# A change to a kernel

A Trainium2 kernel in raw Bass. Each change is traced through the code before it is run; then its result is given, and at the end why.

## The inputs

From the reference program:

~~~python
D_MODEL = 1024
BATCH = 1
SEQ = 512
DEPTH = 2
GRID_W = 64
CTX_LEN = 256
N_AB = (DEPTH + 1) // 2
N_C = DEPTH // 2
A_HEADS = 8
A_KV_HEADS = 2
A_HEAD_DIM = 64
A_WIDTH = A_HEADS * A_HEAD_DIM
A_KV_WIDTH = A_KV_HEADS * A_HEAD_DIM
WINDOW = 128
Q_BLOCK = WINDOW
ROPE_BASE = 10000.0
B_WIDTH = D_MODEL // 2
CONV_W = 3
AB_IN_WIDTH = 2 * A_WIDTH + 2 * A_KV_WIDTH + 4 * B_WIDTH
AB_OUT_WIDTH = A_WIDTH + B_WIDTH
C_HEADS = 8
C_KEY_DIM = 128
C_VAL_DIM = D_MODEL // C_HEADS
C_F_WIDTH = C_HEADS * C_KEY_DIM
C_I_WIDTH = C_HEADS * C_VAL_DIM
C_IN_WIDTH = 3 * C_F_WIDTH + 2 * C_I_WIDTH
CHUNK = 32
DEEPNORM_ALPHA = (2 * DEPTH) ** 0.25
DEEPNORM_BETA = (8 * DEPTH) ** -0.25
LN_EPS = 1e-5
RMS_EPS = 1e-6
N_EVEN = (DEPTH + 1) // 2
N_ODD = DEPTH // 2
HEAD_DIM = 64
ATT_HEADS = D_MODEL // (2 * HEAD_DIM)
ATT_WIDTH = ATT_HEADS * HEAD_DIM
ROPE_DIM = HEAD_DIM // 4
ROPE_THETA = 500000.0
DILATED_BRANCHES = ((128, 1), (512, 4), (2048, 16))
ATT_BLOCK = 128
NEG_INF = -1e30
def setup_inputs(seed=0):
    out = dict(first_inputs(seed))
    for name, value in second_inputs(seed + 1).items():
        if name != "x":
            out[name + "_2"] = value
    return out
def setup_inputs(seed=0):
    import zlib
    import numpy as np
    out = dict(_drawn_inputs(seed))
    spreads = {}
    factors = {'ctx': 3.771,
     'sink_ab': 64.0,
     'gnorm_c': 6.724,
     's5_a_re_2': 200.0,
     'rg_conv_b_2': 3.287,
     'rg_b_r_2': 62.602,
     'rg_b_i_2': 26.327,
     's5_a_im_2': 30.32,
     's5_log_dt_2': 36.08,
     's5_b_re_2': 42.248,
     's5_b_im_2': 40.176,
     's5_c_re_2': 41.632,
     's5_c_im_2': 40.872}
    for name, (base, spread) in spreads.items():
        noise = np.random.default_rng([zlib.crc32(name.encode()), seed]).standard_normal(out[name].shape)
        drawn = base * np.exp(spread * noise) if base else spread * noise
        out[name] = __import__('jax').numpy.asarray(drawn.astype(out[name].dtype))
    for name, factor in factors.items():
        out[name] = (out[name] * factor).astype(out[name].dtype)
    return out
~~~

## The kernel

This version passes the check below. Parts that the changes do not touch are left out, as marked.

~~~python
from contextlib import ExitStack
import numpy as np
import concourse.bass as bass
from concourse import mybir
F32 = mybir.dt.float32
U32 = mybir.dt.uint32
I32 = mybir.dt.int32
ALU = mybir.AluOpType
ACT = mybir.ActivationFunctionType
AX = mybir.AxisListType
P = 128
D = 1024
KD = D // P
L = 512
LC = 256
TL = L // P
TC = LC // P
LT = L + LC
HEADS = 8
# ... lines 20 to 27 left out
WC = 256
WSLOTS = 3
HH = 2
# ... lines 31 to 99 left out
def program(nc, a, out, stop=99):
    lay, tw = table_layout()
    ctx = ExitStack()
    with ctx:
        sems = {}
        def sem(name):
            if name not in sems:
                sems[name] = ctx.enter_context(nc.semaphore(name))
            return sems[name]
# ... lines 109 to 115 left out
        def view(at, *dims, name="part"):
            made_views[0] += 1
            t = nc.alloc_sbuf_tensor_at(f"{name}{made_views[0]}", [P, *dims], F32, offset=base + 4 * at)
            return t[(slice(None),) * (1 + len(dims))]
# ... lines 120 to 124 left out
        VEC = view(take_words(256), 256, name="vectors")
        MOD = view(take_words(96), 2, 24, 2, name="mods")
        SC = view(take_words(16), KD, 2, name="silu_cond")
        SM = view(take_words(512), 512, name="small")
# ... lines 129 to 135 left out
        HT = view(ht_at, KD, LT, name="acts")
# ... lines 137 to 170 left out
        HZ, HT_, HK, HP = hg
# ... lines 172 to 185 left out
        STEPS = [(hb, d) for hb in range(HEADS // HH) for d in range(2)]
        products = {}
        def c_slots(st):
            hb, d = STEPS[st]
            units = [("z", st + 1, part) for part in range(3)] if st + 1 < len(STEPS) else []
# ... lines 191 to 292 left out
            return sem("products_filled"), products[unit] + 1
        def product_emptied(unit):
            return sem("products_emptied"), products[unit] + 1
# ... lines 296 to 302 left out
        V_C, V_CC, V_BADA, V_CONV, V_NPRE, V_NFFN = 0, 8, 16, 64, 76, 92
# ... lines 304 to 358 left out
        NT_ATT = {"A": TL + TC, "E": TL}
# ... lines 360 to 366 left out
        def _(pe):
# ... lines 368 to 419 left out
            def split_f(name, pieces, eng, ctx_on, xh, xl, by="a", ready=None):
                hi, lo = split_chunk(name, pieces, by=by)
                for part, t0, n in ((".lat", 0, L), (".ctx", L, LC))[:2 if ctx_on else 1]:
                    ps = take(name + part, eng)
                    for m in range(2):
                        ms, o = slice(m * P, (m + 1) * P), ps[:, m * n:(m + 1) * n]
# ... lines 426 to 433 left out
            def split_t(name, wt, c0, tiles, eng, yh, yl, w_hi=W_HI, ready=None):
                hi, lo = split_chunk(name, cols(wt, c0), KD, w_hi)
                for gi, g in enumerate([g for g in (range(0, 4), range(4, 6)) if g.start < tiles]):
                    ps = take(f"{name}.t{gi}", eng)
                    for j, t in enumerate(g):
                        o, ts = ps[:, j * WC:(j + 1) * WC], slice(t * P, (t + 1) * P)
# ... lines 440 to 582 left out
            def y_product(o, t, hi, lo):
                ts = slice(t * P, (t + 1) * P)
# ... lines 585 to 600 left out
            def between(unit):
# ... lines 602 to 615 left out
                ms = slice(m * P, (m + 1) * P)
# ... lines 617 to 658 left out
                    pe.wait_ge(sem("products_emptied"), n - 1)
# ... lines 660 to 675 left out
                last.then_inc(sem("products_filled"), 1)
                if part == C_PARTS[kind] - 1:
                    released.append((sem("products_filled"), n + 1))
            def levels(st, i):
                d = STEPS[st][1]
                pe.wait_ge(sem("hg_w"), 7 * st + i + 1)
# ... lines 682 to 701 left out
            for st, (hb, d) in enumerate(STEPS):
                b, q = st % 2, hb % 2
                K_, Q_, I_ = HK[b], HQ[q], HI[q]
# ... lines 705 to 709 left out
                pe.wait_ge(sem("hg_k"), st + 1)
                pe.wait_ge(*product_emptied(("q", hb, 1)))
# ... lines 712 to 718 left out
                for part, chs in enumerate((seq[0:4], seq[4:5])):
                    ps = take(f"kt{st}.{part}", "a")
                    for j, ch in enumerate(chs):
                        for h in range(HH):
                            o = (HH * j + h) * P
                            last = pe.transpose(ps[:, o:o + P], HZ[b][:, h, ch * P:(ch + 1) * P], IDENT)
# ... lines 725 to 729 left out
                pe.wait_ge(*product_emptied(("i", hb, 2)))
# ... lines 731 to 746 left out
                for j in range(2, 6):
                    for h in range(HH):
                        o = seq[j] * WC + h * P
                        last = pe.matmul(ps[:, o:o + P], HT_[b][:, h, seq[j] * P:(seq[j] + 1) * P], HS[:, j - 1, h, :],
# ... lines 751 to 886 left out
            def ffn(l, n):
# ... lines 888 to 892 left out
                for what, half, c in ffn_steps():
# ... lines 894 to 904 left out
                    for ci, kt in enumerate(DOWN[half]):
# ... lines 906 to 908 left out
                        for t in range(TL):
                            o = pair[t // 2][:, t % 2 * 512:(t % 2 + 1) * 512]
                            ts = slice(t * P, (t + 1) * P)
# ... lines 912 to 945 left out
            for c in range(4):
                hi, lo = split_chunk(f"om{c}", cols(a["od_w_out_2"][0], c * WC))
                ps = take(f"om{c}.t0", "a")
                for k in range(KD):
                    if c == 0:
                        pe.wait_ge(sem("rg_out_lo"), k + 1)
                    for t in range(TL):
                        o, ts = ps[:, t * WC:(t + 1) * WC], slice(t * P, (t + 1) * P)
# ... lines 954 to 982 left out
        def _(act):
            ch_ = Chain(act, "act_chain")
            link = ch_.link
            def pair(label, dst, c, ctx_, func=ACT.Copy):
                n, t0 = (LC, L) if ctx_ else (L, 0)
                act.wait_ge(*fill_of(label))
                act.activation(dst[:, 2 * c:2 * c + 2, t0:t0 + n], bank(label)[:, 0:2 * n].rearrange("p (m t) -> p m t", m=2),
                               func).then_inc(emptied["a"], 1)
            def hi_upto(name):
                while made["a"] <= split_no[name]:
# ... lines 993 to 1000 left out
                    act.activation(w_hi[:, 0:kt, :], WR[:, slot, 0:kt, :], ACT.Copy).then_inc(done, 1)
            def bcast_row(dst, src):
                return act.dma_start(dst, src.partition_broadcast(P))
# ... lines 1004 to 1011 left out
            for t in range(6):
                act.wait_ge(*fill_of(f"h0.{t}"))
                act.activation(HT[:, :, t * P:(t + 1) * P], bank(f"h0.{t}")[:, :].rearrange("p (k c) -> p k c", k=KD),
                               ACT.Copy).then_inc(emptied["a"], 1)
            def mod_row_copy(l, j):
# ... lines 1017 to 1019 left out
                act.activation(MR[0:2, j % 2, :], bank(f"mr{l}.{j}")[0:2, 0:WC], ACT.Copy).then_inc(emptied["a"], 1)
            def mod_columns(l, j):
                act.wait_ge(*fill_of(f"mod{l}.{j}"))
                for m in range(2):
                    g = 24 * l + 2 * j + m
                    ins = act.activation(MOD[:, l, 2 * j + m, :], bank(f"mod{l}.{j}")[:, 2 * m:2 * m + 2], ACT.Identity,
                                         bias=VEC[:, V_BADA + g:V_BADA + g + 1])
# ... lines 1027 to 1033 left out
            def gate_tables():
                for j in range(2):
                    act.wait_ge(*fill_of(f"gate0.{j}"))
                    ps = bank(f"gate0.{j}")
                    act.activation(GT[:, j, :], ps[:, :], ACT.Copy).then_inc(emptied["a"], 1)
# ... lines 1039 to 1042 left out
            for i in range(2 * KD):
                t0, t1 = ((0, L), (L, LT))[i // KD]
                act.wait_ge(sem("h0_made"), i + 1)
                act.activation(H_HI[:, i % KD, t0:t1], HT[:, i % KD, t0:t1], ACT.Copy).then_inc(sem("h_hi"), 1)
# ... lines 1047 to 1067 left out
            act.activation(AVT[:, :, :], ring[units["vtok"][0] % 3][:, 0:6 * P].rearrange("p (t c) -> p t c", t=6), ACT.Copy).then_inc(emptied["a"], 1)
# ... lines 1069 to 1071 left out
            def attention(kind, PB, PT, scale, sink, between, fill=None):
                n = NT_ATT[kind] * HEADS
                for what, i in att_events(n, FILLS[kind]):
# ... lines 1075 to 1077 left out
                    elif what == "scores":
# ... lines 1079 to 1088 left out
                        ins = act.activation(PB[:, i % 2, 0:nb * P], ps[:, 0:nb * P], ACT.Exp,
                                             bias=SM[:, col:col + 1], scale=scale,
                                             accum_out=SM[:, col + 8:col + 9])
                        ins.then_inc(emptied["a"], 1)
                        if h == HEADS - 1 and sink:
                            act.wait_ge(sem(f"{kind}_sinkarg"), qt + 1)
                            s0 = 64 + 8 * (qt % 2)
                            act.activation(SM[:, s0:s0 + 8], SM[:, s0:s0 + 8], ACT.Exp).then_inc(sem(f"{kind}_sink"), 1)
                    elif what == "turn" and i % 2 == 0:
# ... lines 1098 to 1102 left out
                        act.activation(PT[:, i % 2, 0:nb * P], ps[:, 0:nb * P], ACT.Copy).then_inc(emptied["a"], 1)
            def y_hi(qt):
                ts = slice(qt * P, (qt + 1) * P)
                act.wait_ge(sem("conv"), 8)
                act.wait_ge(*read_of(f"Ao{qt}"))
                act.activation(Y_HI[:, :, ts], AY[:, :, ts], ACT.Copy).then_inc(sem("y_hi"), 1)
            names = [f"{nm}{c}" for nm, _ in AB_BETWEEN for c in range(2)]
            def woven(unit):
                if unit[0] == "mod":
                    if unit[1]:
                        mod_columns(1, unit[1] - 1)
                    mod_row_copy(1, unit[1])
                    if unit[1] == MOD_FIRST - 1:
                        hi_upto("y0.0")
                elif unit[0] == "y":
                    if unit[1:] == (0, 0):
                        mod_columns(1, MOD_FIRST - 1)
                    if unit[2] == 0:
                        hi_upto(f"y0.{unit[1] + 1}" if unit[1] < 3 else "yc0.0")
                elif unit[2:] == (0, 0) and unit[:2] != ("cg", 1):
                    hi_upto(names[names.index(f"{unit[0]}{unit[1]}") + 1])
            attention("A", APB, APT, 0.125, True, lambda i: y_hi(i - 36) if 36 <= i < 40 else None, woven)
            for qt in range(4, 6):
                y_hi(qt)
            for unit in Y_AFTER:
                woven(unit)
            hi_upto("yc0.3")
            def ln_root(k, t0, t1):
                act.wait_ge(sem("ln_var"), k)
                act.activation(SM[:, 96 + t0:96 + t1], SM[:, 96 + t0:96 + t1], ACT.Sqrt).then_inc(sem("ln_root"), 1)
            ln_root(1, 0, 4)
            ln_root(2, 4, 6)
            mod_run(1, MOD_FIRST, 12)
            for t in (1, 3, 5):
                act.wait_ge(*fill_of(f"h1.{t}"))
                j = 0 if t < TL else 1
                for k in range(KD):
                    ins = act.activation(HT[:, k, t * P:(t + 1) * P], bank(f"h1.{t}")[:, k * P:(k + 1) * P], ACT.Identity,
                                         bias=MOD[:, 1, k, j:j + 1], scale=MOD[:, 1, 8 + k, j:j + 1])
                ins.then_inc(emptied["a"], 1)
            if stop <= 1:
                return
            bcast_row(GN, a["gnorm_c"][0]).then_inc(sem("gn_in"), 16)
            act.wait_ge(*fill_of("gate1.0"))
            ps = bank("gate1.0")
            act.activation(GT[:, 0, :], ps[:, :], ACT.Copy).then_inc(emptied["a"], 1)
            def take_product(unit):
                kind, k, part = unit
                act.wait_ge(*product_filled(unit))
                ps = product_bank(unit)
                two = ps[:, :].rearrange("p (t c) -> p t c", t=2)
                if kind == "z" and part < 2:
                    ins = act.activation(HZ[k % 2][:, part, 0:L], ps[:, 0:L], ACT.Copy)
                elif kind == "z":
                    ins = act.activation(HZ[k % 2][:, :, L:LT], two, ACT.Copy)
                elif kind == "q":
                    ins = act.activation(HQ[k % 2][:, part, :], ps[:, 0:L], ACT.Silu)
                elif kind == "i":
                    ins = act.activation(HI[k % 2][:, 2 * part:2 * part + 2, :], two, ACT.Copy)
                else:
                    ins = act.activation(CG[:, 2 * part:2 * part + 2, k * WC:(k + 1) * WC], two, ACT.Silu)
                ins.then_inc(sem("products_emptied"), 1)
            DEC = [SM[:, 128 + 12 * b:140 + 12 * b] for b in range(2)]
            def log1p_exp(st):
                t = HT_[st % 2]
# ... lines 1168 to 1192 stand in the diff
            level_exp(0)
            level_exp(1)
            for st, (hb, d) in enumerate(STEPS):
                more = st + 1 < len(STEPS)
                slots = c_slots(st)
                def between(i):
                    if slots[i]:
                        take_product(slots[i])
                if st:
                    act.wait_ge(*fill_of(f"su{st - 1}.1"))
                for part, n in enumerate((4 * HH, HH)):
                    act.wait_ge(*fill_of(f"kt{st}.{part}"))
                    act.activation(HKT[part][:, :, :], bank(f"kt{st}.{part}")[:, 0:n * P].rearrange("p (h c) -> p h c", h=n),
                                   ACT.Copy).then_inc(emptied["a"], 1)
                level_exp(7 * st + 2)
                between(0)
                level_exp(7 * st + 3)
                between(1)
# ... lines 1211 to 1221 stand in the diff
                    state_factors(st + 1)
                between(5)
                if more:
                    level_exp(7 * st + 7)
                    level_exp(7 * st + 8)
                between(6)
                between(7)
            act.wait_ge(sem("c_ms"), 1)
            act.activation(SM[:, 160:192], SM[:, 160:192], ACT.Sqrt).then_inc(sem("c_root"), 1)
            act.dma_start(SM[32:48, 240:242], a["s5_log_dt_2"][0].rearrange("(j g) -> j g", g=2)).then_inc(sem("s5_dt_in"), 16)
            act.dma_start(SROW[0:16, :], a["s5_a_re_2"][0].rearrange("(j g) p -> j (g p)", g=2)).then_inc(sem("s5_rows_in"), 16)
            act.dma_start(SROW[16:32, :], a["s5_a_im_2"][0].rearrange("(j g) p -> j (g p)", g=2)).then_inc(sem("s5_rows_in"), 16)
            for s in range(CH):
                act.dma_start(SROW[48:64, 32 * s:32 * s + 32], a["s5_d_2"][0].rearrange("(j g) c -> j (g c)", g=2)).then_inc(sem("s5_rows_in"), 16)
            for k, nm in enumerate(("re", "im")):
                act.dma_start(SCRAW[k], a[f"s5_c_{nm}_2"][0].rearrange("(i g) c p -> (g c) i p", i=4)).then_inc(sem("s5_c_in"), 16)
                act.dma_start(SBRAW[k], a[f"s5_b_{nm}_2"][0].rearrange("(j g) p c -> (g p) j c", g=2)).then_inc(sem("s5_b_in"), 16)
            bcast_row(BC[:, 0, :], a["ln_g"][1]).then_inc(sem("bc_in"), 16)
            bcast_row(BC[:, 1, :], a["ln_b"][1]).then_inc(sem("bc_in"), 16)
            hi_upto("y1.1")
            for t in range(4):
                act.wait_ge(*fill_of(f"cy{t}"))
                ps = bank(f"cy{t}")
                ts = slice(t * P, (t + 1) * P)
                act.activation(HT[:, :, ts], ps[:, :].rearrange("p (k c) -> p k c", k=KD), ACT.Copy).then_inc(emptied["a"], 1)
                act.wait_ge(*read_of(f"cy{t}"))
                act.activation(C_HI[:, :, ts], HT[:, :, ts], ACT.Copy).then_inc(sem("cy_hi"), 1)
            pr = lambda k: SPR[:, k, :]
            act.wait_ge(*read_of("s5rows"))
            act.activation(pr(2), pr(2), ACT.Exp).then_inc(sem("s5_dt"), 1)
            act.wait_ge(sem("s5_ang"), 1)
            act.activation(pr(5), pr(3), ACT.Exp)
            act.activation(pr(2), pr(3), ACT.Exp, scale=float(CH))
            act.activation(pr(6), pr(6), ACT.Sin)
            act.activation(pr(7), pr(7), ACT.Sin).then_inc(sem("s5_sc"), 1)
            hi_upto("y1.3")
            ln_root(3, 0, 4)
            if stop <= 2:
                return
            def row_stats(name, at, ready=None, lo=0, hi=D, col=200):
                src, junk = at
                for t in range(TL):
                    if ready:
                        act.wait_ge(sem(ready), t + 1)
                    ins = act.activation(junk[:, t, lo:hi], src[:, t, lo:hi], ACT.Square, accum_out=SM[:, col + t:col + t + 1])
                ins.then_inc(sem(name), 1)
            def root(name, n):
                act.wait_ge(sem(name + "_ms"), n)
                act.activation(SM[:, 200:204], SM[:, 200:204], ACT.Sqrt).then_inc(sem(name + "_root"), 1)
            def pre_norm(n, ready, dst):
                row_stats("rms_sum", (X, dst), ready)
                root("rms", 2 * n - 1)
                act.wait_ge(sem("rms_inv"), 2 * n - 1)
                for t in range(TL):
                    act.activation(dst[:, t, :], X[:, t, :], ACT.Copy, scale=SM[:, 200 + t:201 + t]).then_inc(sem("xn_ready"), 1)
            def post_norm(n, name, dst, junk, ahead):
                for c in range(4):
                    act.wait_ge(*fill_of(f"{name}{c}.t0"))
                    ps = bank(f"{name}{c}.t0")
                    ins = act.activation(dst[:, :, c * WC:(c + 1) * WC], ps[:, :].rearrange("p (t c) -> p t c", t=4), ACT.Copy)
# ... lines 1282 to 1284 left out
                    if c >= 2:
                        act.wait_ge(*read_of(f"{name}{c}.t0"))
                        row_stats("rms_part" if c == 2 else "rms_sum", (dst, junk), None, 3 * WC * (c - 2), WC * (c + 1), 204 if c == 2 else 200)
# ... lines 1288 to 1291 left out
            def s5_weights(k):
                act.wait_ge(*fill_of(f"sw{k}1"))
                act.activation(SWT[k][:, 8:16, :], bank(f"sw{k}1")[:, :].rearrange("p (j c) -> p j c", j=8),
                               ACT.Copy).then_inc(emptied["a"], 1)
# ... lines 1296 to 1300 left out
            for c in range(2):
                act.wait_ge(*fill_of(f"eu{c}"))
                act.activation(U_TOK[:, 8 * c:8 * c + 8, :, :].rearrange("p j s c -> p s j c"),
                               bank(f"eu{c}")[:, :].rearrange("p (s j c) -> p s j c", s=CH, j=8), ACT.Copy).then_inc(emptied["a"], 1)
            for k in range(2):
                s5_weights(k)
            for k in range(2):
                act.activation(SBR4[k][:, :, :, :], SBB[k].unsqueeze(2).to_broadcast([P, PAIRS, CH, SC_]),
                               ACT.Copy).then_inc(sem("s5_rep"), 1)
# ... lines 1310 to 1316 left out
            for c in range(2):
                act.wait_ge(*fill_of(f"ev{c}.t0"))
                ps = bank(f"ev{c}.t0")
                act.activation(EV[:, :, c * WC:(c + 1) * WC], ps[:, :].rearrange("p (t c) -> p t c", t=4), ACT.Copy).then_inc(emptied["a"], 1)
# ... lines 1321 to 1323 left out
            def glu(unit):
                c = unit[1]
                act.wait_ge(*fill_of(f"glu{c}"))
                act.activation(EU[:, 2 * c:2 * c + 2, :], bank(f"glu{c}")[:, :].rearrange("p (m t) -> p m t", m=2),
                               ACT.Sigmoid).then_inc(emptied["a"], 1)
# ... lines 1329 to 1332 left out
            for t in range(TL):
                ts = slice(t * P, (t + 1) * P)
                act.wait_ge(*read_of(f"Eo{t}"))
                act.activation(E_HI[:, :, ts], EY[:, :, ts], ACT.Copy).then_inc(sem("ey_hi"), 1)
# ... lines 1337 to 1339 left out
            def x_hi_parts(index):
                for t in range(TL):
                    ts = slice(t * P, (t + 1) * P)
                    act.wait_ge(*read_of(f"n{index + 2}.{t}"))
                    act.activation(X_HI[:, :, ts], NT[:, :, ts], ACT.Copy).then_inc(sem("x_hi"), 1)
            def ffn(l, n, ready):
                pre_norm(n, ready, FX)
                x_hi_parts(2 * l)
                for step, (what, half, c) in enumerate(ffn_steps()):
                    if what == "pair":
# ... lines 1350 to 1356 left out
                        act.activation(F_HI[c - HALVES[half][0]][:, :, :], FSG[:, q % 2], ACT.Copy).then_inc(sem("f_hi"), 1)
                    else:
                        if half == 0:
                            for g in range(2):
                                act.wait_ge(*fill_of(f"fm{l}0{c}.{g}"))
                                act.activation(FX[:, 2 * g:2 * g + 2, c * 512:(c + 1) * 512],
                                               bank(f"fm{l}0{c}.{g}")[:, :].rearrange("p (t c) -> p t c", t=2), ACT.Copy).then_inc(emptied["a"], 1)
# ... lines 1364 to 1376 left out
            link(act.activation(SM[:, 216:224], SM[:, 216:224], ACT.Exp, scale=-1.0))
            act.activation(SM[:, 216:224], SM[:, 216:224], ACT.Ln, bias=ONES[:, 0:1]).then_inc(sem("lam_ln"), 1)
            pair("rz0.lat", RZG, 0, 0, ACT.Gelu_apprx_tanh)
            for nm, dst, v0 in (("r", RA, V_BR), ("i", RGI, V_BI)):
                for h in range(4):
                    act.wait_ge(*fill_of(f"rg{nm}{h}"))
                    ps = bank(f"rg{nm}{h}")
                    for m in range(2):
                        t = 2 * h + m
                        last = act.activation(dst[:, t, :], ps[:, m * L:(m + 1) * L], ACT.Sigmoid, bias=VEC[:, v0 + t:v0 + t + 1])
# ... lines 1387 to 1392 left out
            for t in range(8):
                link(act.activation(RTH[:, t, :], RA[:, t, :], ACT.Tanh, scale=SM[:, 224 + t:225 + t]))
                act.activation(RA[:, t, :], RA[:, t, :], ACT.Exp, scale=SM[:, 232 + t:233 + t]).then_inc(sem("rg_a"), 1)
# ... lines 1396 to 1404 left out
            for t in range(8):
                act.wait_ge(sem("rg_out"), t + 1)
                act.activation(R_HI[:, t, :], RM[:, t, :], ACT.Copy).then_inc(sem("rg_out_hi"), 1)
# ... lines 1408 to 1412 left out
        def _(dve):
            ch_ = Chain(dve, "dve_chain")
            link = ch_.link
            def gate_diag(l, n):
                for j in range(n):
                    if j:
                        dve.wait_ge(*fill_of(f"gate{l}.{j - 1}"))
                    dve.tensor_tensor(DG[:, :, :], IDENT.unsqueeze(1).to_broadcast([P, KD, P]),
                                      MOD[:, l, 16:24, j].unsqueeze(2).to_broadcast([P, KD, P]),
# ... lines 1422 to 1431 left out
            def join_part(label, c, t0, nt, tmp):
                dve.wait_ge(*fill_of(label))
                gate = GT[:, 0 if t0 < TL else 1, c * WC:(c + 1) * WC].unsqueeze(1).to_broadcast([P, nt, WC])
# ... lines 1435 to 1439 left out
            def join_gated(name, tiles, tmp, between):
                for c in range(4):
                    for g, t0, nt in ((0, 0, 4), (1, 4, 2)):
# ... lines 1443 to 1446 left out
                        gate = GT[:, g, c * WC:(c + 1) * WC].unsqueeze(1).to_broadcast([P, nt, WC])
# ... lines 1448 to 1453 left out
            def layer_norm(k, name, t0, t1, bc_count, between=None):
# ... lines 1455 to 1465 left out
                for t in range(t0, t1):
                    link(dve.scalar_tensor_tensor(out=X[:, t, :], in0=X[:, t, :], scalar=SM[:, 104 + 2 * t:105 + 2 * t],
                                                  in1=BC[:, 0, :], op0=ALU.subtract, op1=ALU.mult))
# ... lines 1469 to 1499 left out
            cosb = lambda n: tab("cos_ax").unsqueeze(1).to_broadcast([P, n, L])
            sinb = lambda n: tab("sin_ax").unsqueeze(1).to_broadcast([P, n, L])
# ... lines 1502 to 1563 left out
            def attention(kind, PT, OT, scale, sink, finish, between, fill=None):
                n = NT_ATT[kind] * HEADS
                for what, i in att_events(n, FILLS[kind]):
# ... lines 1567 to 1569 left out
                    elif what == "scores":
# ... lines 1571 to 1584 left out
                        ins = dve.tensor_scalar(SM[:, col:col + 1], SM[:, 80:81], -scale,
# ... lines 1586 to 1599 left out
                    elif what == "finish":
# ... lines 1601 to 1614 left out
                        dve.tensor_tensor(OT[:, qt % 2, :].rearrange("p (h c) -> p h c", h=HEADS),
                                          obank[qt % 2][:, :].rearrange("p (h c) -> p h c", h=HEADS),
                                          SM[:, 82:90].unsqueeze(2).to_broadcast([P, HEADS, DH]),
# ... lines 1618 to 1637 left out
            DEC = [SM[:, 128 + 12 * b:140 + 12 * b].rearrange("p (h c) -> p h c", h=HH) for b in range(2)]
            PL = [SM[:, 352 + 12 * b:364 + 12 * b].rearrange("p (h c) -> p h c", h=HH) for b in range(2)]
            def abs_z(st):
                z = HZ[st % 2]
                dve.wait_ge(*product_emptied(("z", st, 2)))
                dve.scalar_tensor_tensor(out=HT_[st % 2][:, :, :], in0=z[:, :, :], scalar=-1.0, in1=z[:, :, :],
                                         op0=ALU.mult, op1=ALU.max).then_inc(sem("hg_abs"), 1)
            def log_f_and_sums(st):
                b = st % 2
                dve.wait_ge(sem("hg_ln"), st + 1)
                dve.scalar_tensor_tensor(out=HT_[b][:, :, :], in0=HZ[b][:, :, :], scalar=0.0, in1=HT_[b][:, :, :],
                                         op0=ALU.min, op1=ALU.subtract).then_inc(sem("hg_lf"), 1)
                dve.wait_ge(sem("hg_lf"), st + 1)
                for h in range(HH):
                    dve.tensor_tensor_scan(HP[b][:, h, 0:L], tab("chunk"), HT_[b][:, h, 0:L], 0.0, ALU.mult, ALU.add)
                    last = dve.tensor_tensor_scan(HP[b][:, h, L:LT], tab("chunk", 0, LC), HT_[b][:, h, L:LT], 0.0, ALU.mult, ALU.add)
                link(last)
                link(dve.tensor_copy(PL[b], HP[b][:, :, :].rearrange("p h (c t) -> p h c t", t=P)[:, :, :, P - 1]))
                dve.tensor_copy(DEC[b], PL[b]).then_inc(sem("hg_sums"), 1)
            def state_operands(st):
                b, q = st % 2, STEPS[st][0] % 2
                dve.wait_ge(sem("hg_k"), st + 1)
                dve.wait_ge(sem("hg_exps"), st + 1)
                dve.tensor_tensor(HZ[b][:, :, :], HZ[b][:, :, :], HK[b][:, :, :], ALU.mult).then_inc(sem("hg_ks"), 1)
                dve.wait_ge(*product_emptied(("q", STEPS[st][0], 1)))
                dve.tensor_tensor(HT_[b][:, :, 0:L], HT_[b][:, :, 0:L], HQ[q][:, :, :], ALU.mult).then_inc(sem("hg_qi"), 1)
            def level_operand(g):
                st, li = divmod(g, 7)
                hb, d = STEPS[st]
                dve.wait_ge(sem("hg_wexp"), g + 1)
                w4 = HW[g % 2][:, :, :].rearrange("p g (b s h) -> p g b s h", s=2, h=LEVELS[li])
                for side in range(2):
                    f = (HK[st % 2] if side == d else HQ[hb % 2])[:, :, 0:L]
                    f4 = f.rearrange("p g (b s h) -> p g b s h", s=2, h=LEVELS[li])
                    last = dve.tensor_tensor(w4[:, :, :, side, :], w4[:, :, :, side, :], f4[:, :, :, side, :], ALU.mult)
                last.then_inc(sem("hg_w"), 1)
            def diagonal(st):
                hb, d = STEPS[st]
                dve.wait_ge(*fill_of(f"dg{st}"))
                src = bank(f"dg{st}")[:, :].rearrange("p (j c) -> p j c", j=TL * HH)
                idb = IDENT.unsqueeze(1).to_broadcast([P, TL * HH, P])
# ... lines 1679 to 1686 left out
            def level_scores(st, i):
                hb, d = STEPS[st]
# ... lines 1689 to 1692 left out
                m = m.rearrange("p (b h) -> p b h", h=h2).unsqueeze(1).to_broadcast([P, TL * HH, nb, h2])
# ... lines 1694 to 1697 left out
            def states(st):
                b, seq = st % 2, hg_seq(STEPS[st][1])
                for part, js in enumerate((range(0, 4), range(4, 5))):
# ... lines 1701 to 1703 left out
                    for j in js:
# ... lines 1705 to 1708 left out
                        for h in range(HH):
                            ins = dve.scalar_tensor_tensor(out=HS[:, j, h, :], in0=HS[:, j - 1, h, :], scalar=DEC[b][:, h, seq[j]:seq[j] + 1],
# ... lines 1711 to 1716 left out
            def across(st):
                hb, d = STEPS[st]
# ... lines 1719 to 1738 left out
            for st, (hb, d) in enumerate(STEPS):
                more = st + 1 < len(STEPS)
# ... lines 1741 to 1752 left out
                if more:
# ... lines 1754 to 1756 left out
                if more:
# ... lines 1758 to 1762 left out
                if more:
# ... lines 1764 to 1770 left out
            dve.wait_ge(*product_emptied(("g", 3, 1)))
            g3 = lambda t: CG[:, t, :].rearrange("p (h c) -> p h c", h=HEADS)
            for t in range(TL):
                last = dve.tensor_tensor(g3(t), g3(t), GN.unsqueeze(1).to_broadcast([P, HEADS, P]), ALU.mult)
# ... lines 1775 to 1777 left out
            for t in range(TL):
                link(dve.tensor_tensor(o3(t), o3(t), MS[:, t, :].unsqueeze(2).to_broadcast([P, HEADS, P]), ALU.mult))
# ... lines 1780 to 1783 left out
            def sine_args(ang, s_, c_, tmp, ready):
# ... lines 1785 to 1791 left out
                link(dve.tensor_tensor(c_, c_, tmp, ALU.subtract))
# ... lines 1793 to 1798 left out
            sub = lambda o, x, y: link(dve.tensor_tensor(o, x, y, ALU.subtract))
# ... lines 1800 to 1833 left out
            def s5_inputs():
                dve.wait_ge(sem("s5_b_in"), 32)
                wr, wi = (pr(k).unsqueeze(2).to_broadcast([P, 16, 16]) for k in (11, 12))
# ... lines 1837 to 1847 left out
            dve.tensor_copy(SROW[32:48, :].rearrange("j (g p) -> j g p", g=2),
                            SM[32:48, 240:242].unsqueeze(2).to_broadcast([16, 2, DH])).then_inc(sem("s5_dt_rows"), 1)
# ... lines 1850 to 1869 left out
            def pre_norm(n, v0):
                inv_rms(2 * n - 1)
                for t in range(TL):
                    dve.wait_ge(*fill_of(f"n{n}.{t}"))
                    ps = bank(f"n{n}.{t}")
                    dve.tensor_tensor(HT[:, :, t * P:(t + 1) * P], ps[:, :].rearrange("p (k c) -> p k c", k=KD),
                                           VEC[:, v0:v0 + 8].unsqueeze(2).to_broadcast([P, KD, P]), ALU.mult).then_inc(emptied["v"], 1)
            def weighted(src, G, b, c):
                cs = slice(c * WC, (c + 1) * WC)
                link(dve.tensor_tensor(G[:, :, cs], src[:, :, cs], BC[:, b, cs].unsqueeze(1).to_broadcast([P, TL, WC]), ALU.mult))
# ... lines 1880 to 1898 left out
            def s5_readout():
                dve.wait_ge(sem("s5_h"), 1)
                ar, ai = (pr(k).unsqueeze(2).to_broadcast([P, PAIRS, SC_]) for k in (9, 10))
                for j in range(CH):
# ... lines 1903 to 1908 left out
                    ins = dve.tensor_tensor(im1, im1, ST4, ALU.subtract)
# ... lines 1910 to 1913 left out
            def s5_skips():
                for s in range(CH):
                    q = slice(32 * s, 32 * s + 32)
                    last = dve.tensor_tensor(SDG[q], IDENT[q, q].unsqueeze(1).to_broadcast([32, PAIRS, SC_]),
                                             SD[q].unsqueeze(2).to_broadcast([32, PAIRS, SC_]), ALU.mult)
# ... lines 1919 to 1921 left out
            def s5_turned(label, dst):
                dve.wait_ge(*fill_of(label))
                dve.tensor_copy(dst, bank(label)[:, :].rearrange("p (j c) -> p j c", j=8)).then_inc(emptied["v"], 1)
            def s5_kernel(u):
                dve.wait_ge(*fill_of(f"sk{u}"))
                ps = bank(f"sk{u}")
                for s in range(CH):
                    q = slice(32 * s, 32 * s + 32)
                    dst = HT[q, 4 * u:4 * u + 4, L:LT].rearrange("p k (h n) -> p k h n", h=2)
                    src = ps[q, :].rearrange("p (k h n) -> p k h n", k=4, h=2)
                    if s < CH - 1:
                        dve.tensor_copy(dst[:, :, :, 32 * s + 32:P], src[:, :, :, 32:P - 32 * s])
                    last = dve.tensor_tensor(dst[:, :, :, 32 * s:32 * s + 32], src[:, :, :, 0:32],
                                             SDG[q, 8 * u:8 * u + 8, :].rearrange("p (k h) c -> p k h c", h=2), ALU.add)
                last.then_inc(emptied["v"], 1)
            def s5_step(st):
# ... lines 1938 to 1953 left out
                link(dve.tensor_tensor(bi, bi, SP2, ALU.subtract))
                for j in range(4):
                    rho = pr(2)[:, 4 * st + j:4 * st + j + 1].to_broadcast([P, n])
# ... lines 1957 to 1970 left out
                dve.tensor_tensor(hr, hr, SP1[:, :, 0:n], ALU.subtract)
                dve.tensor_tensor(hi, hi, SP2[:, :, 0:n], ALU.add).then_inc(sem("s5_h"), 1)
            def s5_powers():
                ar, ai = (pr(k).unsqueeze(2).to_broadcast([P, PAIRS, SC_]) for k in (9, 10))
# ... lines 1975 to 1977 left out
                for s in range(CH - 2, -1, -1):
# ... lines 1979 to 1983 left out
                    dve.tensor_tensor(re1, re1, SDG, ALU.subtract)
# ... lines 1985 to 2002 left out
            cosb = lambda n: COSP.unsqueeze(1).to_broadcast([P, n, L])
            sinb = lambda n: SINP.unsqueeze(1).to_broadcast([P, n, L])
# ... lines 2005 to 2042 left out
            def split_norm(n, v0):
                inv_rms(2 * n - 1)
                for t in range(TL):
                    ts = slice(t * P, (t + 1) * P)
                    dve.wait_ge(*fill_of(f"n{n}.{t}"))
                    dve.tensor_tensor(NT[:, :, ts], bank(f"n{n}.{t}")[:, :].rearrange("p (k c) -> p k c", k=KD),
                                      VEC[:, v0:v0 + 8].unsqueeze(2).to_broadcast([P, KD, P]), ALU.mult).then_inc(emptied["v"], 1)
# ... lines 2050 to 2082 left out
                        dve.tensor_tensor(o, o, bank(f"fm{l}1{c}.{g}")[:, :].rearrange("p (t c) -> p t c", t=2), ALU.add).then_inc(emptied["v"], 1)
                    hi_upto(names[at + 1])
                    dve.wait_ge(*read_of(f"fm{l}1{c}.1"))
                    for x in range(2):
                        weighted(FX, FG, 1, 2 * c + x)
                post_norm(n, FG)
            ffn(0, 2, 96)
            if stop <= 4:
                return
            lam, sp = VEC[:, V_LAM:V_LAM + 8], SM[:, 216:224]
            dve.scalar_tensor_tensor(out=sp, in0=lam, scalar=-1.0, in1=lam, op0=ALU.mult, op1=ALU.max).then_inc(sem("lam_abs"), 1)
            hi_upto("rx0")
            split_norm(3, V_NPRE + 8)
            hi_upto("rx1")
            dve.wait_ge(sem("lam_ln"), 1)
            link(dve.tensor_scalar(SM[:, 224:232], lam, -1.0, 0.0, ALU.mult, ALU.max))
            link(dve.tensor_tensor(sp, sp, SM[:, 224:232], ALU.add))
            link(dve.tensor_scalar(SM[:, 224:232], sp, 8.0, None, ALU.mult))
            dve.tensor_scalar(SM[:, 232:240], sp, -8.0, None, ALU.mult).then_inc(sem("rg_sp"), 1)
            dve.wait_ge(sem("x_hi"), 2 * TL)
            dve.wait_ge(sem("x_lo"), 2 * TL)
            link(dve.memset(RXB[:, :, 0:3], 0.0))
            for t in range(8):
                c = t // 2
                if t % 2 == 0:
                    dve.wait_ge(*fill_of(f"rx{c}.lat"))
                    dve.tensor_copy(RXB[:, 2 * c:2 * c + 2, 3:3 + L], two(bank(f"rx{c}.lat"), L)).then_inc(emptied["v"], 1)
                    dve.wait_ge(*read_of(f"rx{c}.lat"))
                    if c < 3:
                        hi_upto(("rx2", "rx3", "rz0")[c])
                wcol = lambda j: VEC[:, V_RCW + 8 * j + t:V_RCW + 8 * j + t + 1]
                link(dve.tensor_scalar(RXC[:, t, :], RXB[:, t, 0:L], wcol(0), VEC[:, V_RCB + t:V_RCB + t + 1], ALU.mult, ALU.add))
                for j in (1, 2, 3):
                    ins = dve.scalar_tensor_tensor(out=RXC[:, t, :], in0=RXB[:, t, j:j + L], scalar=wcol(j), in1=RXC[:, t, :],
                                                   op0=ALU.mult, op1=ALU.add)
                    if j < 3:
                        link(ins)
                ins.then_inc(sem("rg_conv"), 1)
            dve.wait_ge(*read_of("rgi3"))
            dve.wait_ge(sem("rg_conv"), 8)
            for t in range(8):
                dve.wait_ge(sem("rg_a"), t + 1)
                dve.tensor_tensor(RGI[:, t, :], RGI[:, t, :], RXC[:, t, :], ALU.mult)
                if t >= 2:
                    dve.wait_ge(sem("rg_msq"), t - 1)
                link(dve.tensor_tensor(RA2[t % 2], RA[:, t, :], RA[:, t, :], ALU.mult))
                dve.scalar_tensor_tensor(out=RM[:, t, :], in0=RA2[t % 2], scalar=1.0, in1=RTH[:, t, :],
                                         op0=ALU.add, op1=ALU.mult).then_inc(sem("rg_msq"), 1)
            for t in range(8):
                dve.wait_ge(sem("rg_mult"), t + 1)
                link(dve.tensor_tensor(RGI[:, t, :], RGI[:, t, :], RM[:, t, :], ALU.mult))
                link(dve.tensor_tensor_scan(RXC[:, t, :], RA[:, t, :], RGI[:, t, :], 0.0, ALU.mult, ALU.add))
            dve.wait_ge(*read_of("rz3.lat"))
            for t in range(8):
                dve.tensor_tensor(RM[:, t, :], RXC[:, t, :], RZG[:, t, :], ALU.mult).then_inc(sem("rg_out"), 1)
            mixer_norm(3, "om", 128, MX3, G3)
            if stop <= 5:
                return
# ... lines 2141 to 2164 stand in the diff
                if g >= 2:
                    pool.wait_ge(*fill_of(f"lv{(g - 2) // 7}.{(g - 2) % 7}"))
                n = L // (2 * h2)
                p4 = HP[st % 2][:, :, 0:L].rearrange("p g (b s h) -> p g b s h", s=2, h=h2)
                w4 = HW[g % 2][:, :, :].rearrange("p g (b s h) -> p g b s h", s=2, h=h2)
                ref = p4[:, :, :, 0, h2 - 1:h2] if d == 0 else p4[:, :, :, 1, 0:1]
                ref = ref.to_broadcast([P, HH, n, h2])
                pool.tensor_tensor(w4[:, :, :, 0, :], ref, p4[:, :, :, 0, :], ALU.subtract)
                pool.tensor_tensor(w4[:, :, :, 1, :], p4[:, :, :, 1, :], ref, ALU.subtract).then_inc(sem("hg_warg"), 1)
            def lo_upto(name):
                while made["lo"] <= split_no[name]:
                    i = made["lo"]
                    slot, kt, w_hi = splits[i][:3]
                    pool.wait_ge(*splits[i][6:8])
                    pool.tensor_tensor(W_LO[slot][:, 0:kt, :], WR[:, slot, 0:kt, :], w_hi[:, 0:kt, :], ALU.subtract).then_inc(sem("w_lo"), 1)
                    made["lo"] += 1
            lo_upto("q0")
            for i in range(2 * KD):
                t0, t1 = ((0, L), (L, LT))[i // KD]
                pool.wait_ge(sem("h_hi"), i + 1)
                pool.tensor_tensor(H_LO[:, i % KD, t0:t1], HT[:, i % KD, t0:t1], H_HI[:, i % KD, t0:t1], ALU.subtract).then_inc(sem("h_lo"), 1)
            lo_upto("cg1")
            for qt in range(6):
                ts = slice(qt * P, (qt + 1) * P)
                if qt == 0:
                    lo_upto("y0.0")
                if qt == 4:
                    lo_upto("y0.3")
                pool.wait_ge(sem("y_hi"), qt + 1)
# ... lines 2194 to 2213 stand in the diff
            pool_link = Chain(pool, "pool_chain").link
            tt = pool.tensor_tensor
            EC, ES = lambda k: SPR[:, 14 + k, :], lambda k: SPR[:, 23 + k, :]
            def s5_powers():
                link = pool_link
                pool.wait_ge(sem("s5_sc"), 1)
                pool.tensor_copy(EC(0), SPR[:, 7, :])
                link(pool.tensor_copy(ES(0), SPR[:, 6, :]))
                t1, t2 = SP3[:, 0, 0:16], SP3[:, 0, 16:32]
                for k in range(8):
                    tt(t1, EC(k), EC(k), ALU.mult)
                    tt(ES(k + 1), EC(k), ES(k), ALU.mult)
                    link(tt(t2, ES(k), ES(k), ALU.mult))
                    tt(EC(k + 1), t1, t2, ALU.subtract)
                    link(tt(ES(k + 1), ES(k + 1), ES(k + 1), ALU.add))
            def s5_tables():
                link = pool_link
                def doubled(js, k):
                    n = 1 << k
                    lo, hi = slice(0, n), slice(n, 2 * n)
                    R, I = SCOS[:, js, :], SSIN[:, js, :]
                    m = js.stop - js.start
                    c, s_ = (v(2 + k)[:, js].unsqueeze(2).to_broadcast([P, m, n]) for v in (EC, ES))
                    T = tab("chunk", 0, m * n).rearrange("p (j t) -> p j t", j=m)
                    tt(R[:, :, hi], R[:, :, lo], c, ALU.mult)
                    tt(T, R[:, :, lo], s_, ALU.mult)
                    link(tt(I[:, :, hi], I[:, :, lo], s_, ALU.mult))
                    link(tt(R[:, :, hi], R[:, :, hi], I[:, :, hi], ALU.subtract))
                    link(tt(I[:, :, hi], I[:, :, lo], c, ALU.mult))
                    return tt(I[:, :, hi], I[:, :, hi], T, ALU.add)
                pool.memset(SCOS[:, :, 0:1], 1.0)
                link(pool.memset(SSIN[:, :, 0:1], 0.0))
                for k in range(6):
                    link(doubled(slice(0, PAIRS), k))
                pool.wait_ge(sem("x2_ready"), TL)
                link(doubled(slice(0, 8), 6))
                doubled(slice(8, PAIRS), 6).then_inc(sem("s5_tables"), 1)
                pool.wait_ge(sem("s5_tables"), 1)
            def x_lo_parts(index):
                for t in range(TL):
                    ts = slice(t * P, (t + 1) * P)
                    pool.wait_ge(sem("x_hi"), TL * index + t + 1)
                    pool.tensor_tensor(X_LO[:, :, ts], NT[:, :, ts], X_HI[:, :, ts], ALU.subtract).then_inc(sem("x_lo"), 1)
            def ffn(l):
                lo_upto(f"fg{l}.0")
                x_lo_parts(2 * l)
                lo_upto(f"fu{l}.0")
                names = []
                for what, half, c in ffn_steps():
                    names += [f"fg{l}.{c}", f"fu{l}.{c}"] if what == "pair" else [f"fm{l}{half}{c}.{ci}" for ci in range(3)]
                names += names[-1:] * 2
                at = 0
                for what, half, c in ffn_steps():
                    at += 2 if what == "pair" else 3
                    lo_upto(names[at])
                    if what == "pair":
                        q = l * (KF // 2) + c
                        pool.wait_ge(sem("f_hi"), q + 1)
                        i = c - HALVES[half][0]
                        pool.tensor_tensor(F_LO[i][:, :, :], FSG[:, q % 2], F_HI[i][:, :, :], ALU.subtract).then_inc(sem("f_lo"), 1)
                    lo_upto(names[at + 1])
            def own_lo(name, dst, src, hi, n, cut):
                for i in range(n):
                    pool.wait_ge(sem(f"{name}_hi"), i + 1)
                    pool.tensor_tensor(cut(dst, i), cut(src, i), cut(hi, i), ALU.subtract).then_inc(sem(f"{name}_lo"), 1)
# ... lines 2279 to 2321 left out
~~~

## The check

Each version is built for the chip and then run in the instruction-level simulator with its race detector on. The run must end, and the outputs must be finite and agree with the reference within bounds. A version can fail by a data race, a semaphore race, a deadlock, NaN or inf, wrong values, a read of memory that it has not written, or a refusal by the build. The simulator fills memory that was never written with NaN and refuses most reads of bytes that still belong to an earlier tile.

## Change 1, to the kernel above

~~~diff
--- before.py
+++ after.py
@@ -1168,25 +1168,36 @@
                 act.wait_ge(sem("hg_abs"), st + 1)
                 link(act.activation(t[:, :, :], t[:, :, :], ACT.Exp, scale=-1.0))
                 act.activation(t[:, :, :], t[:, :, :], ACT.Ln, bias=ONES[:, 0:1]).then_inc(sem("hg_ln"), 1)
+            PL = [SM[:, 352 + 12 * b:364 + 12 * b].rearrange("p (h c) -> p h c", h=HH) for b in range(2)]
             def keys(st):
-                act.wait_ge(sem("hg_karg"), st + 1)
-                k = HK[st % 2]
-                act.activation(k[:, :, :], k[:, :, :], ACT.Exp).then_inc(sem("hg_k"), 1)
+                if st >= 2:
+                    act.wait_ge(sem("hg_w"), 7 * (st - 1))
+                act.wait_ge(*product_emptied(("z", st, 2)))
+                act.activation(HK[st % 2][:, :, :], HZ[st % 2][:, :, :], ACT.Sigmoid, scale=-1.0).then_inc(sem("hg_k"), 1)
             def state_factors(st):
                 b, d = st % 2, STEPS[st][1]
-                act.wait_ge(sem("hg_arg"), st + 1)
+                act.wait_ge(sem("hg_sums"), st + 1)
                 act.activation(DEC[b], DEC[b], ACT.Exp)
-                act.activation(HZ[b][:, :, :], (HP if d else HZ)[b][:, :, :], ACT.Exp)
-                act.activation(HT_[b][:, :, 0:L], (HT_ if d else HP)[b][:, :, 0:L], ACT.Exp).then_inc(sem("hg_exps"), 1)
+                if d:
+                    act.wait_ge(sem("hg_excl"), STEPS[st][0] + 1)
+                    act.activation(HZ[b][:, :, :], HP[b][:, :, :], ACT.Exp)
+                act.wait_ge(sem("hg_k"), st + 1)
+                for h in range(HH):
+                    for c in range(TL if d else TL + TC):
+                        cs = slice(c * P, (c + 1) * P)
+                        last = act.activation((HT_ if d else HZ)[b][:, h, cs], HP[b][:, h, cs], ACT.Exp, scale=-1.0, bias=PL[b][:, h, c:c + 1])
+                if d == 0:
+                    last = act.activation(HT_[b][:, :, 0:L], HP[b][:, :, 0:L], ACT.Exp)
+                last.then_inc(sem("hg_exps"), 1)
             def level_exp(g):
                 act.wait_ge(sem("hg_warg"), g + 1)
                 act.activation(HW[g % 2][:, :, :], HW[g % 2][:, :, :], ACT.Exp).then_inc(sem("hg_wexp"), 1)
             for part in range(3):
                 take_product(("z", 0, part))
+            keys(0)
             log1p_exp(0)
             for part in range(2):
                 take_product(("q", 0, part))
-            keys(0)
             for part in range(3):
                 take_product(("i", 0, part))
             state_factors(0)
@@ -1211,11 +1222,10 @@
                 level_exp(7 * st + 4)
                 between(2)
                 if more:
+                    keys(st + 1)
                     log1p_exp(st + 1)
                 level_exp(7 * st + 5)
                 between(3)
-                if more:
-                    keys(st + 1)
                 level_exp(7 * st + 6)
                 between(4)
                 if more:
@@ -2141,24 +2151,12 @@
             ffn(1, 4, 128)
         @block.gpsimd
         def _(pool):
-            PL = [SM[:, 352 + 12 * b:364 + 12 * b].rearrange("p (h c) -> p h c", h=HH) for b in range(2)]
-            def key_args(st):
-                b = st % 2
-                pool.wait_ge(sem("hg_lf"), st + 1)
-                pool.tensor_tensor(HK[b][:, :, :], HT_[b][:, :, :], HZ[b][:, :, :], ALU.subtract).then_inc(sem("hg_karg"), 1)
-            def state_args(st):
+            def exclusive(st):
                 b, d = st % 2, STEPS[st][1]
-                pool.wait_ge(sem("hg_sums"), st + 1)
                 if d == 1:
+                    pool.wait_ge(sem("hg_sums"), st + 1)
                     pool.tensor_tensor(HP[b][:, :, :], HP[b][:, :, :], HT_[b][:, :, :], ALU.subtract).then_inc(sem("hg_excl"), 1)
                     pool.wait_ge(sem("hg_excl"), STEPS[st][0] + 1)
-                pool.wait_ge(sem("hg_karg"), st + 1)
-                n = 4 if d else 6
-                dst = (HT_ if d else HZ)[b]
-                for h in range(HH):
-                    c3 = lambda ap: ap[:, h, 0:n * P].rearrange("p (c t) -> p c t", t=P)
-                    last = pool.tensor_tensor(c3(dst), PL[b][:, h, 0:n].unsqueeze(2).to_broadcast([P, n, P]), c3(HP[b]), ALU.subtract)
-                last.then_inc(sem("hg_arg"), 1)
             def level_args(g):
                 st, li = divmod(g, 7)
                 d, h2 = STEPS[st][1], LEVELS[li]
@@ -2194,20 +2192,16 @@
                 pool.tensor_tensor(Y_LO[:, :, ts], AY[:, :, ts], Y_HI[:, :, ts], ALU.subtract).then_inc(sem("y_lo"), 1)
             lo_upto("yc0.3")
             if stop >= 2:
-                key_args(0)
-                state_args(0)
+                pool.wait_ge(sem("hg_sums"), 1)
                 level_args(0)
                 level_args(1)
                 for st in range(len(STEPS)):
                     more = st + 1 < len(STEPS)
-                    for i in (2, 3, 4):
+                    for i in range(2, 7):
                         level_args(7 * st + i)
                     if more:
-                        key_args(st + 1)
-                    level_args(7 * st + 5)
-                    if more:
-                        state_args(st + 1)
-                    level_args(7 * st + 6)
+                        exclusive(st + 1)
+                        pool.wait_ge(sem("hg_sums"), st + 2)
                     if more:
                         level_args(7 * st + 7)
                         level_args(7 * st + 8)
~~~

### Trace

1. The diff, in order.
   - ACT gains `PL`, a view of SM words 352..375.
   - `keys(st)` now writes HK[st%2] as `Sigmoid(-HZ)`. It waits on `hg_w` (st >= 2) and on `product_emptied(("z", st, 2))`, and no longer on `hg_karg`.
   - `state_factors` waits on `hg_sums`, `hg_excl` (d = 1) and `hg_k`. It forms Exp(PL - HP) per head and chunk through `bias` and `scale=-1.0`.
   - `keys(0)` moves ahead of `log1p_exp(0)`, and `keys(st+1)` moves ahead of `log1p_exp(st+1)`.
   - Pool loses `key_args` and the subtraction into HZ/HT_. It keeps `exclusive` and waits on `hg_sums` itself.
   - In the Pool loop, levels 5 and 6 now come before `exclusive(st+1)`.

2. Values of `keys`. DVE makes HT_ = min(z,0) - ln(1+exp(-|z|)), which is ln sigmoid(z). The old argument HT_ - z is ln sigmoid(-z), so the old HK is sigmoid(-z), and the new line computes exactly that. A large positive z gives 0 and a large negative z gives 1, so the value stays finite.

3. Does `keys` read complete z? HZ[k%2] is written by `take_product` on ACT. At st = 0 all three z parts come before `keys(0)`, and its wait covers part 2. At a middle trip, `keys(st+1)` stands after `between(2)`. The slot list is partly left out. However, `log1p_exp(st+1)` already stood at this point, waiting on `hg_abs`, and `abs_z` itself waits on `product_emptied(("z", st, 2))`. A z part taken later by ACT would have stopped the passing version there. The new wait is therefore met by earlier ACT instructions, and it also orders the read after the write.

4. Does writing HK[b] race with readers from two steps back? Take `keys(2)`, called in trip st = 1. It waits for `hg_w >= 7`, meaning level operands 0..6 of step 0 are done. `keys(7)`, the last, is called in trip 6 and waits for 42, which is steps 0..5 complete.
   - `state_operands(0)` also reads HK[0]. The DVE queue is strict FIFO, and ACT has by now passed `level_exp(11)`, which needs Pool's `level_args(11)`, which waits on the fill of `lv1.2`, beyond all of step 0.
   - PE's diagonal product of step 0 also reads K_. By the Trainium skill's TensorE page, matmuls complete in program order. ACT has passed `fill_of("kt1.*")` and Pool `lv1.2`, both later in PE's stream.
   The old rows have no reader left.

5. Does the first HK write hit an older tenant? The placement lines are left out. Before the change Pool wrote HK[0] after `hg_lf`; now ACT writes it after the z products. Those products need the acts of layer 1, which follow the norm over X. That norm needs the y matmuls, and those need the last Y_LO and W_LO splits from Pool. ACT has also passed `fill_of("gate1.0")`. HZ and HT_ are written at this same point in the passing version. The printed lines show no tenant of HK that outlives these; the layout itself cannot be verified.

6. `state_factors` for d = 0, st = 0. The required results are HZ = exp(PL - HP) over six chunks and HT_[0:L] = exp(HP).
   - The loop runs `range(TL + TC)`, c = 0..5, slices 0..767 of HZ; scale -1 and bias PL[:, h, c] give PL - HP. Then HT_ = exp(HP).
   - PL is complete: DVE links its copy ahead of the DEC copy that increments `hg_sums`.
   - Other readers of HZ are DVE's abs and min (complete by `hg_sums`) and ACT's sigmoid (`hg_k` >= 1). DVE's scans of HT_ are also complete by `hg_sums`.

7. `state_factors` for d = 1, st = 1. HP must be exclusive while PL stays inclusive. Pool subtracts HT_ from HP and increments `hg_excl`; ACT waits for 1 (st = 7 waits for 4, the fourth increment). HZ = exp(HP) comes before the `hg_k` wait. Can it overwrite z while `keys(1)` reads it? `keys(1)` is earlier on the same FIFO engine, followed by the linked Exp and by Ln, whose `hg_ln` increment leads DVE to `hg_sums`, on which this point waits. That closes it by a semaphore chain. HT_ chunks 0..3 are overwritten only after `hg_excl`, so Pool's read of HT_ is finished. The extent 0:L equals the old n = 4.

8. Legality. `bias` is a [P,1] fp32 SBUF operand, and ScalarE applies scale then bias as one fma before the function, as the ScalarE page states. Each instruction covers 128 free elements of SBUF. `PL[b][:, h, c:c+1]` splits 12 words as h = 2, c = 6, the same split DVE uses.

9. Does the one `hg_exps` increment cover DEC and all chunks? It is on the last activation. The ScalarE queue is strict FIFO, and the former DEC and HZ activations also stood before a single trailing increment. Nothing reads a chunk on ACT afterwards. `DEC` has its own words, 128..151, disjoint from 352..375.

10. Later overwriting of HP and PL. DVE rewrites HP[b] and PL[b] for st+2 after `hg_ln >= st+3`. That Ln follows `state_factors(st)` on ACT, so ACT's reads of HP and PL are past. It also follows `level_exp(7(st+1)+4)`, which needs Pool's level arguments beyond step st, so Pool's HP reads are past. The newly added ACT reader of PL is covered.

11. Pool without `key_args`. `level_args(0)` needs HP, and the new `wait_ge(sem("hg_sums"), 1)` gives it. For st+1 = 1, `exclusive` waits for 2, subtracts, then waits for `hg_excl` 1, so `level_args(7)` reads finished data across Q7 cores. For st+1 = 2, `exclusive` does nothing and the outer wait for 3 orders DVE's scan. At st = 7 `more` is false. Level order remains 0, 1, 2..6, 7, 8, and so on, so `hg_warg` counts keep their meaning.

12. Is there a new cycle? In trip 0 Pool runs levels 2..6, then waits for `hg_sums` 2. That needs `hg_ln` 2, issued by ACT after `level_exp(4)`. `exclusive(1)` now lies behind `level_args(6)`, which waits on `lv0.4`. ACT reaches `state_factors(1)` only after `level_exp(6)`, which needs `level_args(6)` anyway, so `hg_exps` gains no new predecessor. `keys(1)` depends only on taken products; `keys(2)` waits for 7, already met by step 4. ACT's own waits on `hg_k` are for an increment already queued ahead. No printed line waits on the removed `hg_karg` or `hg_arg`; left-out lines cannot be checked.

13. Weighing. No fault follows from the printed lines. The riskiest access is the ACT write of HK[st%2] from `keys`, moved earlier and to another engine. It is closed by `act.wait_ge(sem("hg_w"), 7 * (st - 1))` together with the PE fills ACT has already passed. The residual risk is the unseen layout at `keys(0)`. The forecast is a pass.

Verdict before the run: it passes the check (chance of passing: 87 in 100).

### Result

The version passed the check. It also gave the right result on a Trainium2 chip.

## Why change 1 passed

A near version failed with a data race:

~~~text
RaceCondition: Single-core race (core 0)
READ(h_z25_73) without proper synchronization with prior op WRITE(h_z25_73) which is Activation instruction #252, but this READ is only synchronized with Activation instructions through #250.
Prior Instruction I-12281 : ACT Activation wait:S[products_filled]>=3 out=[dt.float32@h_z25_73_set+512:[[1536, 128], [768, 2], [1, 256]]] in=[dt.float32@obank0_set:[[512, 128], [1, 512]], 0, 1, 0] func=ActivationFunctionType.Copy  update:S[products_emptied]++1
[cut]
~~~

From that version to this one:

~~~diff
--- before.py
+++ after.py
@@ -1173,4 +1173,5 @@
                 if st >= 2:
                     act.wait_ge(sem("hg_w"), 7 * (st - 1))
+                act.wait_ge(*product_emptied(("z", st, 2)))
                 act.activation(HK[st % 2][:, :, :], HZ[st % 2][:, :, :], ACT.Sigmoid, scale=-1.0).then_inc(sem("hg_k"), 1)
             def state_factors(st):
@@ -1185,9 +1186,7 @@
                     for c in range(TL if d else TL + TC):
                         cs = slice(c * P, (c + 1) * P)
-                        act.activation((HT_ if d else HZ)[b][:, h, cs], HP[b][:, h, cs], ACT.Exp, scale=-1.0, bias=PL[b][:, h, c:c + 1])
+                        last = act.activation((HT_ if d else HZ)[b][:, h, cs], HP[b][:, h, cs], ACT.Exp, scale=-1.0, bias=PL[b][:, h, c:c + 1])
                 if d == 0:
                     last = act.activation(HT_[b][:, :, 0:L], HP[b][:, :, 0:L], ACT.Exp)
-                else:
-                    last = act.activation(DEC[b][:, 0:1], DEC[b][:, 0:1], ACT.Copy)
                 last.then_inc(sem("hg_exps"), 1)
             def level_exp(g):
~~~

The easiest break is in `keys`. It now reads `HZ[st % 2]` on ACT, and ACT's own `take_product` wrote those bytes just before. The line that orders the pair is `act.wait_ge(*product_emptied(("z", st, 2)))`.

The near version lacked it. Its message names the pair: a READ of `h_z25_73` against I-12281, an ACT `Copy` that waits on `products_filled` >= 3 and writes from element 512 (`L`), two heads of 256. That is z part 2 for step 0. The READ was synchronized only through #250, but the write is #252. The first `keys(0)` therefore had no wait covering its input.

The rule comes from the message: ACT program order does not order an ACT read after an ACT write. The Trainium skill reports a like hazard, a ScalarE accumulator output read stale as the next op's `scale`. That is not this exact pair.

In the kernel before the change, ACT's `keys` read and wrote only HK, behind `hg_karg`. The reader of z was Pool, behind `hg_lf`, which follows DVE's `product_emptied` wait in `abs_z`. The change removed that chain, and the new wait restores the order.

The later overwrite of HZ is held by `hg_k` when d = 0, and by the `hg_ln` to `hg_sums` chain when d = 1.

The trace in hindsight. The forecast was right. Step 3 decided it: it asked whether `keys` reads complete z and found that the new wait "also orders the read after the write". The near message confirms that this wait is needed. Recounted: `keys(2)` waits for 7 and `keys(7)` for 42; `level_args(11)` waits on `lv1.2` and `level_args(6)` on `lv0.4`. Step 13 named the HK write as riskiest, while the near run failed on the z read of step 3. Steps 3 and 5 rested partly on left-out lines (slot list, placement), and step 12 could not check them for waits on removed semaphores. The pass settles those doubts for the simulator, and the chip run gave the right result.

To carry over. When a computation moves onto the ACT engine that also wrote its input, check that a semaphore wait covering that write stands before the read, because the old cross-engine chain may have supplied it.
